# A change to a kernel

A Trainium2 kernel in Tile for eight cores. Each change is traced through the code before it is run; then its result is given, and at the end why.

## The inputs

From the reference program:

~~~python
D_MODEL = 1024
BATCH = 1
SEQ = 2048
DEPTH = 1
N_MEM = 256
MIX_WIDTH = D_MODEL
CONV_WIDTH = MIX_WIDTH // 2
CONV_GROUPS = 8
CONV_K = 3
GLA_HEADS = 4
GLA_DV = (MIX_WIDTH - CONV_WIDTH) // GLA_HEADS
GLA_DK = GLA_DV // 2
GLA_K_TOTAL = GLA_HEADS * GLA_DK
GLA_V_TOTAL = GLA_HEADS * GLA_DV
GLA_LOWRANK = 16
GLA_GATE_NORM = 16.0
GLA_CHUNK = 64
XA_HEADS = 4
XA_HEAD_DIM = D_MODEL // XA_HEADS
D_FF = 4 * D_MODEL
EPS = 1e-6
SPLITS = [CONV_WIDTH, CONV_WIDTH, CONV_WIDTH,
          GLA_K_TOTAL, GLA_K_TOTAL, GLA_V_TOTAL, GLA_V_TOTAL,
          GLA_LOWRANK, GLA_LOWRANK]
W_IN_COLS = int(sum(SPLITS))
kernel_name = "hybrid_conv_gla_memxattn_encoder_block"
_drawn_inputs = setup_float32
def setup_float32(seed: int = 0) -> dict:
    key = jax.random.key(0)
    ks = jax.random.split(key, 24)
    L, D = DEPTH, D_MODEL
    nrm = lambda k, shape, fan_in: jax.random.normal(k, shape, jnp.float32) * (fan_in ** -0.5)
    gain = lambda k, shape: 1.0 + 0.01 * jax.random.normal(k, shape, jnp.float32)
    bias = lambda k, shape: 0.1 * jax.random.normal(k, shape, jnp.float32)
    return {
        "x": jax.random.normal(ks[0], (BATCH, SEQ, D), jnp.float32),
        "mem": jax.random.normal(ks[1], (BATCH, N_MEM, D), jnp.float32),
        "mix_norm": gain(ks[2], (L, D)),
        "w_in": nrm(ks[3], (L, D, W_IN_COLS), D),
        "conv_w": nrm(ks[4], (L, CONV_K, CONV_WIDTH), CONV_K),
        "conv_norm": gain(ks[5], (L, CONV_WIDTH)),
        "w_af": nrm(ks[6], (L, GLA_LOWRANK, GLA_K_TOTAL), GLA_LOWRANK),
        "b_af": bias(ks[7], (L, GLA_K_TOTAL)),
        "w_ab": nrm(ks[8], (L, GLA_LOWRANK, GLA_K_TOTAL), GLA_LOWRANK),
        "b_ab": bias(ks[9], (L, GLA_K_TOTAL)),
        "gla_norm": gain(ks[10], (L, GLA_DV)),
        "w_out": nrm(ks[11], (L, MIX_WIDTH, D), MIX_WIDTH),
        "xa_norm": gain(ks[12], (L, D)),
        "mem_norm": gain(ks[13], (L, D)),
        "w_xq": nrm(ks[14], (L, D, D), D),
        "w_xkv": nrm(ks[15], (L, D, 2 * D), D),
        "w_xo": nrm(ks[16], (L, D, D), D),
        "mlp_norm": gain(ks[17], (L, D)),
        "w_up": nrm(ks[18], (L, D, D_FF), D),
        "w_down": nrm(ks[19], (L, D_FF, D), D_FF),
        "final_norm": gain(ks[20], (D,)),
    }
def setup_float32(seed=0):
    import zlib
    import numpy as np
    out = dict(_drawn_inputs(seed))
    spreads = {}
    factors = {'mix_norm': 4.293,
     'conv_norm': 8.0,
     'b_af': 5.133,
     'b_ab': 4.993,
     'gla_norm': 8.0,
     'xa_norm': 8.0,
     'mem_norm': 8.0,
     'mlp_norm': 7.247,
     'final_norm': 5.925}
    for name, (base, spread) in spreads.items():
        noise = np.random.default_rng([zlib.crc32(name.encode()), seed]).standard_normal(out[name].shape)
        drawn = base * np.exp(spread * noise) if base else spread * noise
        out[name] = __import__('jax').numpy.asarray(drawn.astype(out[name].dtype))
    for name, factor in factors.items():
        out[name] = (out[name] * factor).astype(out[name].dtype)
    return out
def setup_inputs():
    return {k: jnp.asarray(v).astype(jnp.bfloat16) for k, v in setup_float32(0).items()}
~~~

## The kernel

This version passes the check below. Parts that the changes do not touch are left out, as marked.

~~~python
import numpy as np
import concourse.bass as bass
import concourse.tile as tile
from concourse import mybir
from concourse.libnrt import PhysicalAddress, get_dma_mask_from_physical, logical_to_physical_core_id
BF = mybir.dt.bfloat16
F32 = mybir.dt.float32
FH = mybir.dt.float16
AF = mybir.ActivationFunctionType
OP = mybir.AluOpType
AX = mybir.AxisListType
ET = mybir.EngineType
EPS = 1e-6
# ... lines 14 to 20 stand in the diff
    nc = tc.nc
    V, S, G, PE = nc.vector, nc.scalar, nc.gpsimd, nc.tensor
    out = outs[0] if isinstance(outs, (list, tuple)) else outs
    pid = nc.partition_id()
    import ml_dtypes
    bf = ml_dtypes.bfloat16
    sidx = np.arange(128)[:, None]
    cidx = np.arange(128)[None, :]
    u16 = lambda a: np.ascontiguousarray(a).view(np.uint16)
    cst_np = np.concatenate([
        u16(np.eye(128, dtype=np.float16)), u16(np.eye(128, dtype=bf)), u16(np.ones((128, 128), dtype=bf)),
        u16(np.kron(np.eye(2), np.ones((64, 64))).astype(bf)),
        (sidx <= cidx).astype(np.uint16),
# ... lines 34 to 58 stand in the diff
        es.enter_context(tc.manual_schedule(engines={ET.PE, ET.Activation, ET.DVE, ET.Pool, ET.SP}))
# ... lines 60 to 66 stand in the diff
        ident, ones, blk1 = (ck[:, i * 128:i * 128 + 128].bitcast(BF) for i in (1, 2, 3))
        maskt = ck[:, 512:640]
# ... lines 69 to 76 stand in the diff
        def rows(ap1d):
            return ap1d.rearrange("(k p) -> k p", p=128)
        S.dma_start(out=prow[0:8, :], in_=rows(ins["mix_norm"][0]))
        wab = cst.tile([33, 512], BF, name="wab")
        V.memset(wab[:], 0.0)
        epst = cst.tile([128, 1], F32, name="epst")
        V.memset(epst[:], EPS)
        lnst = cst.tile([128, 1], F32, name="lnst")
        V.memset(lnst[:], -float(np.log(16.0)))
        S.dma_start(out=wab[0:16, 0:256], in_=ins["w_af"][0])
        S.dma_start(out=wab[16:32, 256:512], in_=ins["w_ab"][0])
        S.preload_act_table_set("natural_log_exp_and_others")
# ... lines 89 to 95 stand in the diff
                src = src.rearrange("j d -> (j d)")
# ... lines 97 to 104 stand in the diff
            t = wp.tile([128, n], BF, tag="w", name="w_" + key)
            v = t[:].rearrange("p (k n) -> p k n", k=k1 - k0)
            eng.dma_start(out=v, in_=W[key][:, k0:k1, c0:c1])
            return v
        wlr = cst.tile([128, 8, 32], BF, name="wlr")
        nc.sync.dma_start(out=wlr[:], in_=W["w_in"][:, :, 3072:3104])
        w_qk = wchunk("w_in", 0, 8, 1536, 2048)
        memt = big.tile([128, 2, 1024], BF, tag="k4", bufs=8, name="memt")
# ... lines 113 to 131 stand in the diff
        def warm_up(n):
            for i in range(n):
                PE.matmul(pw[:], lhsT=warm[:, 0:128], rhs=warm[:], start=True, stop=True)
        warm_up(9)
        gf = cst.tile([128, 64], F32, name="gf")
        g_mix, g_mem, g_conv, g_gla = gf[:, 0:8], gf[:, 12:20], gf[:, 32:36], gf[:, 36:37]
        g_xa, g_mlp = gf[:, 37:45], gf[:, 45:53]
        def sumsq(xap, n, width, on_act):
            junk = wk.tile([128, 1024], BF, tag="w2k", name="junk", bufs=6)
            ss = wk.tile([128, 1], F32, tag="ss", name="ss", bufs=4)
            if on_act:
                S.activation(junk[:n, :width], xap, AF.Square, accum_out=ss[:n])
            else:
                V.scalar_tensor_tensor(junk[:n, :width], xap, 1.0, xap, OP.mult, OP.mult, accum_out=ss[:n])
            return ss
        def rstd(ss, n, width):
            S.activation(ss[:n], ss[:n], AF.Ln, scale=1.0 / width, bias=epst[:n])
            S.activation(ss[:n], ss[:n], AF.Exp, scale=-0.5)
        def trans_T(xs):
            pa_, pb_ = psum([128, 5, 128], FH), psum([128, 3, 128], FH)
            for k in range(8):
                PE.transpose(pa_[:, k, :] if k < 5 else pb_[:, k - 5, :], xs[:, k * 128:k * 128 + 128], idh)
            return pa_, pb_
        def evac_T(p, dst, g):
            V.tensor_tensor(dst[:, 0:5, :], p[0][:], bcast(g[:, 0:5], 128), OP.mult)
            for k in range(5, 8):
                S.activation(dst[:, k, :], p[1][:, k - 5, :], AF.Copy, scale=g[:, k:k + 1])
        hT = big.tile([128, 8, 258], FH, tag="k4", bufs=8, name="hT")
        ss0 = sumsq(xt[:, 0, :], 128, 1024, True)
        ss1 = sumsq(xt[:, 1, :], 128, 1024, False)
        p_g = psum([128, 8], BF)
        PE.transpose(p_g[:], prow[:], ident[0:8, 0:8])
        V.tensor_copy(gf[:, 0:8], p_g[:])
        warm_up(5)
        rstd(ss0, 128, 1024)
        rstd(ss1, 128, 1024)
        xs_, px = [], []
        for b, ss in ((0, ss0), (1, ss1)):
            xs = wk.tile([128, 1024], FH, tag="w2k", name="xs", bufs=6)
            V.tensor_scalar(xs[:], xt[:, b, :], ss[:], None, OP.mult)
            px.append(trans_T(xs))
# ... lines 173 to 178 stand in the diff
        own = lambda k: hT[:, k, 1:257]
        full = lambda k: hT[:, k, :]
        plr = psum([32, 256])
        proj(plr[:], wlr, 0, 32, own)
        lr = big.tile([33, 256], BF, name="lr")
        V.memset(lr[32:33, :], 1.0)
        S.copy(lr[0:32, :], plr[:])
        pk = psum([128, 2, 256])
        proj(pk[:, 0, :], w_qk, 256, 128, own)
        s16 = 1.0 / 16.0
# ... lines 189 to 198 stand in the diff
        S.activation(la[:, 0, :], pz[0][:], AF.Abs)
        V.tensor_scalar(mn[:, 0, :], pz[0][:], 0.0, None, OP.min)
        S.activation(la[:, 1, :], pz[1][:], AF.Abs)
        S.activation(la[:, 0, :], la[:, 0, :], AF.Exp, scale=-1.0)
        S.activation(la[:, 1, :], la[:, 1, :], AF.Exp, scale=-1.0)
        mss[0] = sumsq(memt[:, 0, :], 128, 1024, False)
        S.activation(la[:, 0, :], la[:, 0, :], AF.Ln, bias=1.0)
        S.activation(la[:, 1, :], la[:, 1, :], AF.Ln, bias=1.0)
        for b in range(2):
            V.tensor_tensor(lah[:, b, :], mn[:, b, :], la[:, b, :], OP.subtract)
        mss[1] = sumsq(memt[:, 1, :], 128, 1024, False)
        kT = big.tile([128, 2, 256], FH, name="kT")
        qT = big.tile([128, 2, 256], FH, name="qT")
        S.copy(kT[:], pk[:])
        pq = psum([128, 2, 256])
        for t in range(2):
            proj(pq[:, t, :], w_qk, t * 128, 128, own)
        vt = big.tile([128, 2, 512], FH, name="vt")
        pv_ = [psum([128, 512]) for b in range(2)]
        def vproj(b, k0, k1):
            for k in range(k0, k1):
                PE.matmul(pv_[b][:], lhsT=hT[:, k, 1 + b * 128:129 + b * 128], rhs=w_v[:, k, :], start=(k == 0), stop=(k == 7))
        vproj(0, 0, 4)
        ppc = [psum([128, 4, 128]) for dd in range(2)]
        phs = psum([128, 8, 2])
        for dd in range(2):
            for t in range(2):
                for b in range(2):
                    fs = slice(dd * 256 + t * 128, dd * 256 + t * 128 + 128)
                    PE.matmul(ppc[dd][:, t * 2 + b, :], lhsT=lah[:, b, fs], rhs=cum[dd], start=True, stop=True)
                    PE.matmul(phs[:, dd * 4 + t * 2 + b, :], lhsT=lah[:, b, fs], rhs=halves, start=True, stop=True)
        ek = big.tile([128, 4, 256], F32, tag="k4", bufs=8, name="ek")
        eq = big.tile([128, 4, 256], F32, tag="k4", bufs=8, name="eq")
        kd = big.tile([128, 4, 256], BF, name="kd")
        qd = big.tile([128, 4, 256], BF, name="qd")
        kd8 = kd[:].rearrange("p i (b t) -> p (i b) t", b=2)
        a12 = cst.tile([128, 8, 2], F32, name="a12")
        a1, a2 = a12[:, :, 0], a12[:, :, 1]
        dcy = cst.tile([128, 8], F32, name="dcy")
        hs_ = cst.tile([128, 8, 2], F32, name="hs_")
        def edir(dst, dd, sign):
            S.activation(dst[:, dd * 2:dd * 2 + 2, :].rearrange("p a b -> p (a b)"), ppc[dd][:].rearrange("p a b -> p (a b)"),
                         AF.Exp, scale=s16 * sign * (1 - 2 * dd))
        for dd in range(2):
            edir(ek, dd, -1)
# ... lines 244 to 264 stand in the diff
        S.copy(vt[:, 0, :], pv_[0][:])
        S.copy(kdt[:, 4:8, :], pkt[1][:])
        S.copy(vt[:, 1, :], pv_[1][:])
        V.tensor_copy(kdt[:, 0:4, :], pkt[0][:])
        mT = big.tile([128, 8, 256], FH, tag="k4", bufs=8, name="mT")
# ... lines 270 to 280 stand in the diff
            edir(eq, dd, 1)
            sl = slice(dd * 2, dd * 2 + 2)
            G.tensor_tensor(qd[:, sl, :], qT[:], eq[:, sl, :], OP.mult)
        U = big.tile([128, 8, 128], F32, tag="k4", bufs=8, name="U")
        payf = big.tile([128, 264], F32, name="pay")
        pay = payf[:, 0:256].bitcast(BF)
        logd = payf[:, 256:264]
        G.memset(logd[:, 4:8], 0.0)
        V.tensor_reduce(logd[:, 0:4], hs_[:].rearrange("p (i b) h -> p i (b h)", b=2), AX.X, OP.add)
        for dd in range(2):
            pu = psum([128, 4, 128])
            for j in range(4):
                i = dd * 4 + j
                t, b = j // 2, j % 2
                for e in range(2):
                    h = t * 2 + e
                    PE.matmul(pu[e * 64:e * 64 + 64, j, :], lhsT=kdt[:, i, e * 64:e * 64 + 64],
                              rhs=vt[:, b, h * 128:h * 128 + 128], start=True, stop=True)
            usc = a2 if dd == 0 else a1
            V.tensor_tensor(U[:, dd * 4:dd * 4 + 4, :], pu[:], bcast(usc[:, dd * 4:dd * 4 + 4], 128), OP.mult)
            for t in range(2):
                i0 = dd * 4 + t * 2
# ... lines 303 to 313 stand in the diff
            fill = iter(fill)
            def step(n=3):
                for _, f in zip(range(n), fill):
                    f()
            pcu = psum([128, 258])
            proj(pcu[:], w_cu, t * 128, 128, full)
            cu = wk.tile([128, 258], FH, tag="w1k", name="cu", bufs=8)
            S.copy(cu[:], pcu[:])
            pcc = psum([128, 258])
            proj(pcc[:], w_cc, t * 128, 128, full)
            step()
            hp = wk.tile([128, 258], F32, tag="w1k", name="hp", bufs=8)
            V.tensor_tensor(hp[:], pcc[:], cu[:], OP.mult)
            step()
            acc = wk.tile([128, 256], F32, tag="w1k", name="acc", bufs=8)
            V.tensor_scalar(acc[:], hp[:, 0:256], gf[:, 20 + t:21 + t], None, OP.mult)
            step()
            V.scalar_tensor_tensor(acc[:], hp[:, 1:257], gf[:, 24 + t:25 + t], acc[:], OP.mult, OP.add)
            step()
            V.scalar_tensor_tensor(acc[:], hp[:, 2:258], gf[:, 28 + t:29 + t], acc[:], OP.mult, OP.add)
            step(99)
            pcb = psum([128, 256])
            proj(pcb[:], w_cb, t * 128, 128, own)
            if t % 2 == 0:
                conv_yc[t // 2] = wk.tile([128, 2, 256], F32, tag="w2k", name="yc", bufs=6)
            V.tensor_tensor(conv_yc[t // 2][:, t % 2, :], pcb[:], acc[:], OP.mult)
# ... lines 340 to 345 left out
        def conv_norm(h):
            yc, sq = conv_yc[h], csq[h]
            pss = psum([128, 512])
            PE.matmul(pss[:], lhsT=blk1, rhs=sq[:].rearrange("p a b -> p (a b)"), start=True, stop=True)
            l = wk.tile([128, 2, 256], F32, tag="w2k", name="rl", bufs=6)
            lf = l[:].rearrange("p a b -> p (a b)")
            S.activation(lf, pss[:], AF.Ln, scale=1.0 / 64, bias=epst[:])
            S.activation(lf, lf, AF.Exp, scale=-0.5)
            for t2 in range(2):
                t = h * 2 + t2
# ... lines 356 to 370 stand in the diff
            for t2 in range(2):
                proj(pg[:, t2, :], w_g, (h * 2 + t2) * 128, 128, own)
            e_ = wk.tile([128, 2, 256], F32, tag="w2k", name="eg", bufs=6)
            S.activation(e_[:], pg[:], AF.Exp, scale=-1.0)
            S.activation(e_[:], e_[:], AF.Ln, bias=1.0)
            S.activation(e_[:], e_[:], AF.Exp, scale=-1.0)
            V.scalar_tensor_tensor(sg[:, h * 2:h * 2 + 2, :], pg[:], g_gla, e_[:], OP.mult, OP.mult)
        po = [None, None]
        def intra(e):
            sl = slice(e * 64, e * 64 + 64)
            pa = [psum([128, 2, 2, 128]) for dd in range(2)]
            for dd in (1, 0):
                for b in range(2):
                    for t in range(2):
                        PE.matmul(pa[dd][:, b, t, :], lhsT=kd8[sl, dd * 4 + t * 2 + b, :],
                                  rhs=qd[sl, dd * 2 + t, b * 128:b * 128 + 128], start=True, stop=True)
            at = wk.tile([128, 2, 2, 128], FH, tag="w1k", name="at", bufs=8)
            S.copy(at[:], pa[1][:])
            V.copy_predicated(at[:].rearrange("p b t c -> p (b t) c"), maskt.unsqueeze(1).to_broadcast([128, 4, 128]),
                              pa[0][:].rearrange("p b t c -> p (b t) c"))
            return at
        def intra_o(e, ats):
            po[e] = psum([128, 2, 2, 128], name=f"po{e}")
            for b in range(2):
                for t in range(2):
                    h = t * 2 + e
                    first = b == 0 and t == 0
                    PE.matmul(po[e][:, t, b, :], lhsT=vt[:, b, h * 128:h * 128 + 128], rhs=ats[:, b, t, :],
                              start=first, stop=False, skip_group_check=not first)
        Sst = big.tile([128, 4, 128], F32, name="Sst")
        Sb = big.tile([128, 8, 128], BF, name="Sb")
        wgt = cst.tile([128, 32], F32, name="wgt")
        def weights():
            lall = cst.tile([128, 32], F32, name="lall")
            incl = cst.tile([128, 32], F32, name="incl")
            ld = rallf[:, :, 256:260]
            lall3 = lall[:].rearrange("p (i j) -> p i j", j=8)
            incl3 = incl[:].rearrange("p (i j) -> p i j", j=8)
            pm3 = pmt[:, 0:32].rearrange("p (i j) -> p i j", j=8)
            V.tensor_tensor(lall3, ld.rearrange("p j i -> p i j"), pm3, OP.mult)
            V.tensor_tensor_scan(incl[:], cfk[:], lall[:], 0.0, OP.mult, OP.add)
            V.tensor_tensor(lall3[:, 0:2, :], incl3[:, 0:2, 7:8].to_broadcast([128, 2, 8]), incl3[:, 0:2, :], OP.subtract)
            V.tensor_tensor(lall3[:, 2:4, :], incl3[:, 2:4, :], lall3[:, 2:4, :], OP.subtract)
            S.activation(wgt[:], lall[:], AF.Exp, scale=s16)
            V.tensor_tensor(wgt[:], wgt[:], pmt[:, 0:32], OP.mult)
        def diags(i):
            def one(n, j):
                V.tensor_scalar(dgw[:, i * 7 + n, :], idh, wgt[:, i * 8 + j:i * 8 + j + 1], None, OP.mult)
# ... lines 419 to 437 stand in the diff
                for t in range(2):
                    for dd in range(2):
                        PE.matmul(po[e][:, t, b, :], lhsT=Sb[sl, dd * 4 + t * 2 + b, :],
                                  rhs=qd[sl, dd * 2 + t, b * 128:b * 128 + 128], start=False, stop=(dd == 1),
                                  skip_group_check=not (b == 0 and t == 0))
# ... lines 443 to 446 left out
        def gla_out(e, sq):
            pof = po[e][:].rearrange("p t b c -> p (t b c)")
            pss = psum([128, 512])
            PE.matmul(pss[:], lhsT=ones, rhs=sq[:], start=True, stop=True)
            l = wk.tile([128, 512], F32, tag="w2k", name="rl", bufs=6)
            S.activation(l[:], pss[:], AF.Ln, scale=1.0 / 128, bias=epst[:])
            S.activation(l[:], l[:], AF.Exp, scale=-0.5)
            on = wk.tile([128, 2, 256], FH, tag="w1k", name="on", bufs=8)
# ... lines 455 to 471 stand in the diff
        V.tensor_copy(gf[:, 36:53], p_g[:, 0:17])
# ... lines 473 to 487 stand in the diff
        h2 = big.tile([128, 8, 256], BF, tag="k4", bufs=8, name="h2")
        sq1 = big.tile([128, 8, 256], BF, tag="k4", bufs=8, name="sq1")
        pwo = {}
        def wout_part(b, h, ks, first=False, last=False):
            bs = slice(b * 128, b * 128 + 128)
            if first:
                pwo[b, h] = psum([128, 4, 128], name=f"pwo{b}{h}")
            p = pwo[b, h]
            for m in range(4):
                mm = h * 4 + m
                if first:
                    PE.matmul(p[:, m, :], lhsT=xt[:, b, mm * 128:mm * 128 + 128], rhs=ident, start=(m == 0), stop=False,
                              skip_group_check=m > 0)
                for k in ks:
                    PE.matmul(p[:, m, :], lhsT=w_o[k // 4][:, k % 4, mm * 128:mm * 128 + 128], rhs=yT[:, k, bs],
# ... lines 503 to 516 left out
        for b in range(2):
            bs = slice(b * 128, b * 128 + 128)
            for h in range(2):
                wout_part(b, h, (5, 7), last=True)
                p = pwo[b, h]
                hs = slice(h * 4, h * 4 + 4)
                V.tensor_tensor(h2[:, hs, bs], p[:], bcast(g_xa[:, hs], 128), OP.mult)
                S.activation(sq1[:, hs, bs], p[:], AF.Square)
                S.copy(x1[:, hs, bs], p[:])
# ... lines 526 to 542 stand in the diff
                PE.matmul(pst[:, 0:1], lhsT=sq1[:, k, half(b)], rhs=ones[:, 0:1], start=(k == 0), stop=(k == 7))
            rq[b] = wk.tile([128, 2], F32, tag="rq", name="rq")
# ... lines 545 to 562 stand in the diff
            hs = slice(h2_ * 2, h2_ * 2 + 2)
            V.tensor_reduce(mx[b][:, hs], p[:], AX.X, OP.max)
            V.tensor_scalar(mx[b][:, hs], mx[b][:, hs], rq[b][:, 1:2], None, OP.mult)
            for e in range(2):
                h = h2_ * 2 + e
                S.activation(pr[b][:, h, :], p[:, e, :], AF.Exp, bias=mx[b][:, h:h + 1], scale=rq[b][:, 0:1], accum_out=sm[b][:, h:h + 1])
        def softnorm(b):
            V.reciprocal(sm[b][:], sm[b][:])
            for h in range(4):
                V.tensor_scalar(pr[b][:, h, :], pr[b][:, h, :], sm[b][:, h:h + 1], None, OP.mult)
        def pT(b):
            ppt = [psum([128, 4, 128], BF) for i in range(2)]
            prT[b] = wk.tile([128, 8, 128], BF, tag="w2k", name="prT", bufs=6)
            for h in range(4):
                for mt in range(2):
# ... lines 578 to 599 stand in the diff
            S.copy(x2b[:, hs, bs], x2[:, hs, bs])
            S.activation(sq2[:, hs, bs], x2[:, hs, bs], AF.Square)
        actt = [big.tile([128, 16, 256], BF, tag="k8" + "ab"[i], name=f"act{i}") for i in range(2)]
        def relu2(p, dst):
            ru = wk.tile([128, 512], BF, tag="w1k", name="ru", bufs=8)
            S.activation(ru[:], p[:].rearrange("p a b -> p (a b)"), AF.Relu)
            r3 = ru[:].rearrange("p (a b) -> p a b", a=p.shape[1])
            V.tensor_tensor(dst, r3, r3, OP.mult)
        upp = {}
        def up_half(c, b, m0, m1):
            if m0 == 0:
                upp[c, b] = psum([128, 4, 128], name="upp")
            p = upp[c, b]
            for m in range(m0, m1):
# ... lines 614 to 642 stand in the diff
        up_half(1, 1, 0, 4)
        for c in range(2, 8):
            for mp in range(2):
                p = psum([128, 2, 256])
                for m in range(2):
                    proj(p[:, m, :], w_up[c], (mp * 2 + m) * 128, 128, lambda k: h3[:, k, :])
                j = c * 4 + mp * 2
                relu2(p, actt[j // 16][:, j % 16:j % 16 + 2, :])
            if c == 2:
                for b in range(2):
                    pst = psum([128, 2])
                    for k in range(8):
                        PE.matmul(pst[:, 0:1], lhsT=sq2[:, k, half(b)], rhs=ones[:, 0:1], start=(k == 0), stop=(k == 7))
                    V.tensor_scalar(r2[:, b:b + 1], pst[:, 0:1], 1.0 / 1024, EPS, OP.mult, OP.add)
                    pt = psum([128, 8, 128], BF)
                    for k in range(8):
                        PE.transpose(pt[:, k, :], x2b[:, k, half(b)], ident)
                    S.copy(x2t[:, b, :], pt[:].rearrange("p a b -> p (a b)"))
                V.reciprocal(r2[:], r2[:])
        ex.close()
        fin = big.tile([128, 2, 1024], BF, tag="k4", bufs=8, name="fin")
        gat = [big.tile([128, 8, 1024], BF, tag="k16" + "ab"[b], name=f"gat{b}") for b in range(2)]
        ov = out[0].rearrange("(r b p) d -> b p r d", r=8, b=2)
        cc = es.enter_context(tc.collective(replica_groups=GROUPS, shared_outs=[gat[0][:], gat[1][:]], sems=5))
        def gather(b, parts):
            for arm in tc.SwitchCoreId([ET.Pool, ET.SP], n=512):
                me = arm.logical % 8
                dst = logical_to_physical_core_id(arm.logical % 128 - me, arm.node_id_4, trn_type="TRN2")
                pa = PhysicalAddress.from_phys(dst)
                free = get_dma_mask_from_physical(arm.pa.phys, dst)
                eng = [e for e in range(16) if free >> e & 1][:NENG]
                for c0, c1, sem in parts:
                    cc.remote_dma(gat[b][:, me, c0:c1], fin[:, b, c0:c1], remote_sem=cc.sems[sem], pid=pa.pnc,
                                  routing_id=pa.rid, dma_engine_mask=sum(1 << e for e in eng))
                if me == 0:
                    for c0, c1, sem in parts:
                        cc.wait_inc(cc.sems[sem], 8 * NENG, acquire=[gat[b][:, :, c0:c1]])
# ... lines 680 to 712 left out
~~~

## The check

Each version is built for the chip and then run in the instruction-level simulator with its race detector on. The run must end, and the outputs must be finite and agree with the reference within bounds. A version can fail by a data race, a semaphore race, a deadlock, NaN or inf, wrong values, a read of memory that it has not written, or a refusal by the build. The simulator fills memory that was never written with NaN and refuses most reads of bytes that still belong to an earlier tile. Tile gives a tile its slot at its first write; tiles of one tag take their slots in the order in which the code first writes them, while other ready work may be reordered; a deadlock over slots is found when the kernel is built. The race detector takes semaphore waits and drains, with what follows from them, as order. Queue order serves between TensorE's matmuls and transposes, except in the row-tile case below; on another engine it does not order a compute instruction's write after an earlier compute instruction's read, whatever the distance. It also counts as data races, when nothing orders them, two engines on one PSUM bank and 32-partition quadrant, reads included; two matmuls from different row tiles of one tiling mode into one bank and quadrant; and two Pool instructions in which different Q7 cores both read or both write the same 16 partitions, the cores being counted from each operand's start partition. A wait on an engine's compute instruction covers its earlier compute instructions. Most reads of SBUF or PSUM bytes last written under another tensor's name are refused, padding included.

## Change 1, to the kernel above

~~~diff
--- before.py
+++ after.py
@@ -14,7 +14,13 @@
 NENG = 8
 GROUPS = [list(range(8))]
 def input_shard_spec():
-    return {}
+    r = ("core_a", "core_b", "hbm")
+    return {
+        "x": (None, r, None),
+        "w_xkv": (None, None, r),
+        "w_xq": (None, r, None),
+        "w_xo": (None, None, r),
+    }
 def bcast(ap, n):
     return ap.unsqueeze(len(ap.shape)).to_broadcast(list(ap.shape) + [n])
 def kernel(tc, ins, outs):
@@ -34,25 +40,25 @@
         u16(((sidx <= cidx) * 1.0 - (sidx < 64)).astype(np.float16)),
         u16(((sidx < cidx) * 1.0 - (sidx < 64)).astype(np.float16)),
         u16(np.concatenate([sidx < 64, sidx >= 64], axis=1).astype(np.float16))], axis=1)
-    pm = np.zeros((8, 128, 36), np.float32)
+    pm = np.zeros((8, 128, 48), np.float32)
     for r in range(8):
         for j in range(8):
             pm[r, :, 0 + j] = j < r
             pm[r, :, 8 + j] = j < r
             pm[r, :, 16 + j] = j > r
             pm[r, :, 24 + j] = j > r
-        pm[r, 0, 32] = r > 0
-        pm[r, 1, 32] = r < 7
+            pm[r, :, 32 + j] = j == r - 1
+            pm[r, :, 40 + j] = j == r + 1
     t_cst = nc.inline_tensor(cst_np, name="cstk")
     t_pm = nc.inline_tensor(pm, name="cpm")
     x = ins["x"][0]
     mem = ins["mem"][0]
     W = {k: ins[k][0].rearrange("(k p) n -> p k n", p=128)
-         for k in ("w_in", "w_out", "w_xq", "w_xkv", "w_xo", "w_up", "w_down")}
+         for k in ("w_in", "w_out", "w_xkv", "w_xo", "w_up", "w_down")}
     from contextlib import ExitStack
     with ExitStack() as es:
         cst = es.enter_context(tc.tile_pool(name="cst", bufs=1))
-        wp = es.enter_context(tc.tile_pool(name="wp", bufs=8))
+        wp = es.enter_context(tc.tile_pool(name="wp", bufs=6))
         big = es.enter_context(tc.tile_pool(name="big", bufs=1))
         wk = es.enter_context(tc.tile_pool(name="wk", bufs=2))
         ps = es.enter_context(tc.tile_pool(name="ps", bufs=8, space=bass.MemoryType.PSUM))
@@ -60,7 +66,6 @@
         def psum(shape, dt=F32, name="bank"):
             return ps.tile(shape, dt, tag="bank", name=name)
         xt = big.tile([128, 2, 1024], BF, tag="k4", bufs=8, name="xt")
-        xh = big.tile([2, 1024], BF, name="xh")
         ck = cst.tile([128, 898], mybir.dt.uint16, name="ck")
         S.dma_start(out=ck[:], in_=t_cst[:])
         idh = ck[:, 0:128].bitcast(FH)
@@ -69,8 +74,7 @@
         cum = [ck[:, 640 + dd * 128:768 + dd * 128].bitcast(FH) for dd in range(2)]
         halves = ck[:, 896:898].bitcast(FH)
         for b in range(2):
-            nc.sync.dma_start(out=xt[:, b, :], in_=x[bass.ds(pid * 256 + b * 128, 128), :])
-        xv = x.rearrange("(r t) d -> r t d", r=8)
+            nc.sync.dma_start(out=xt[:, b, :], in_=x[b * 128:b * 128 + 128, :])
         prow = cst.tile([8, 128], BF, name="prow")
         prow2 = cst.tile([24, 128], BF, name="prow2")
         prow3 = cst.tile([17, 128], BF, name="prow3")
@@ -89,7 +93,7 @@
         off = 0
         G.dma_start(out=wab[32:33, 0:256], in_=ins["b_af"][0:1, :])
         G.dma_start(out=wab[32:33, 256:512], in_=ins["b_ab"][0:1, :])
-        pmt = cst.tile([128, 36], F32, name="pmt")
+        pmt = cst.tile([128, 48], F32, name="pmt")
         for nm, n in (("mem_norm", 8), ("conv_w", 12), ("conv_norm", 4), ("gla_norm", 1), ("xa_norm", 8), ("mlp_norm", 8)):
             src = ins[nm][0]
             if nm == "conv_w":
@@ -97,8 +101,6 @@
             G.dma_start(out=prow2[off:off + n, :] if off < 24 else prow3[off - 24:off - 24 + n, :], in_=rows(src))
             off += n
             if nm == "conv_norm":
-                G.dma_start(out=xh[0:1, :], in_=xv[bass.ds((pid + 7) % 8, 1), 255, :])
-                G.dma_start(out=xh[1:2, :], in_=xv[bass.ds((pid + 1) % 8, 1), 0, :])
                 G.dma_start(out=pmt[:], in_=t_pm[bass.ds(pid, 1), :, :].rearrange("a p f -> (a p) f"))
         def wchunk(key, k0, k1, c0, c1, eng=nc.sync):
             n = (k1 - k0) * (c1 - c0)
@@ -113,19 +115,28 @@
         nc.sync.dma_start(out=memt[:], in_=mem.rearrange("(b p) d -> p b d", p=128))
         w_v = wchunk("w_in", 0, 8, 2048, 2560)
         wkv = cst.tile([128, 8, 256], BF, name="wkv")
-        nc.sync.dma_start(out=wkv[:, :, 0:128], in_=W["w_xkv"][:, :, bass.ds(pid * 128, 128)])
-        nc.sync.dma_start(out=wkv[:, :, 128:256], in_=W["w_xkv"][:, :, bass.ds(pid * 128 + 1024, 128)])
+        nc.sync.dma_start(out=wkv[:], in_=W["w_xkv"])
         w_cu = wchunk("w_in", 0, 8, 1024, 1536)
         w_cc = wchunk("w_in", 0, 8, 512, 1024)
         w_cb = wchunk("w_in", 0, 8, 0, 512)
+        wqs = big.tile([128, 1024], BF, name="wqs")
+        nc.sync.dma_start(out=wqs[:], in_=ins["w_xq"][0])
+        wos = big.tile([128, 8, 128], BF, name="wos")
+        nc.sync.dma_start(out=wos[:], in_=W["w_xo"])
         cfk = cst.tile([128, 32], F32, name="cfk")
         V.memset(cfk[:], 1.0)
         V.memset(cfk[:, 0:32:8], 0.0)
         rallf = big.tile([128, 8, 264], F32, tag="k8a", name="rall")
         rall = rallf[:].bitcast(BF)
         kva = big.tile([128, 8, 512], FH, tag="k8b", name="kva")
+        wqk = big.tile([128, 8, 1024], BF, tag="k16a", name="wqk")
+        vwo = big.tile([128, 8, 8, 128], BF, name="vwo")
+        halg = big.tile([128, 8, 16], FH, name="halg")
         ex = ExitStack()
-        cc = ex.enter_context(tc.collective(replica_groups=GROUPS, shared_outs=[rallf[:], kva[:]], sems=2))
+        cc = ex.enter_context(tc.collective(replica_groups=GROUPS, shared_outs=[rallf[:], kva[:], halg[:], wqk[:], vwo[:]], sems=5))
+        def share(dst, src, i):
+            inc = cc.remote_dma_broadcast_einops(dst, src, remote_sem=cc.sems[i], repeat="R p f -> S p R f")
+            cc.wait_inc(cc.sems[i], inc, acquire=[dst])
         warm = cst.tile([128, 512], BF, name="warm")
         V.memset(warm[:], 0.0)
         pw = psum([128, 512])
@@ -173,6 +184,9 @@
         warm_up(5)
         for b in range(2):
             evac_T(px[b], hT[:, :, 1 + b * 128:129 + b * 128], g_mix)
+        hal = big.tile([128, 8, 2], FH, name="hal")
+        G.tensor_copy(hal[:], hT[:, :, 1:257:255])
+        share(halg[:], hal[:].rearrange("p k s -> p (k s)"), 2)
         def proj(p_ap, w, c0, n, rhs, nk=8):
             for k in range(nk):
                 PE.matmul(p_ap, lhsT=w[:, k, c0:c0 + n], rhs=rhs(k), start=(k == 0), stop=(k == nk - 1))
@@ -189,10 +203,9 @@
         pz = [psum([128, 512]) for b in range(2)]
         for b in range(2):
             PE.matmul(pz[b][:], lhsT=lr[:, b * 128:b * 128 + 128], rhs=wab[:], start=True, stop=True)
-        gw = big.tile([128, 8, 512], F32, tag="k16a", name="gw")
+        gw = wp.tile([128, 4, 512], F32, tag="w", name="gw")
         la, mn = gw[:, 0:2, :], gw[:, 2:4, :]
-        dgw = gw[:, 4:8, :].rearrange("p a b -> p (a b)").bitcast(FH).rearrange("p (j c) -> p j c", c=128)
-        lah = big.tile([128, 2, 512], FH, name="lah")
+        lah = big.tile([128, 2, 512], FH, tag="u2", name="lah")
         proj(pk[:, 1, :], w_qk, 384, 128, own)
         mss = [None, None]
         V.tensor_scalar(mn[:, 1, :], pz[1][:], 0.0, None, OP.min)
@@ -244,21 +257,17 @@
             V.tensor_tensor(kd[:, dd * 2:dd * 2 + 2, :], kT[:], ek[:, dd * 2:dd * 2 + 2, :], OP.mult)
         S.copy(hs_[:], phs[:])
         S.activation(a12[:], hs_[:], AF.Exp, scale=s16)
-        ssh = sumsq(xh[:], 2, 1024, True)
         rstd(mss[0], 128, 1024)
         rstd(mss[1], 128, 1024)
-        rstd(ssh, 2, 1024)
         mxs = []
         for b in range(2):
             xs = wk.tile([128, 1024], FH, tag="w2k", name="xs", bufs=6)
             V.tensor_scalar(xs[:], memt[:, b, :], mss[b][:], None, OP.mult)
             mxs.append(xs)
         V.tensor_tensor(dcy[:], a1, a2, OP.mult)
-        xhs = big.tile([2, 1024], FH, name="xhs")
-        V.tensor_scalar(xhs[:], xh[:], ssh[:2], pmt[0:2, 32:33], OP.mult, OP.mult)
         vproj(0, 4, 8)
         vproj(1, 0, 8)
-        kdt = big.tile([128, 8, 128], BF, name="kdt")
+        kdt = big.tile([128, 8, 128], BF, tag="v2", name="kdt")
         pkt = [psum([128, 4, 128], BF) for dd in range(2)]
         for i in range(8):
             PE.transpose(pkt[i // 4][:, i % 4, :], kd8[:, i, :], ident)
@@ -270,11 +279,7 @@
         p_g = psum([128, 24], BF)
         PE.transpose(p_g[:], prow2[:], ident[0:24, 0:24])
         pm_ = [trans_T(mxs[0])]
-        p_h = psum([128, 8, 2], FH)
-        for k in range(8):
-            PE.transpose(p_h[:, k, :], xhs[:, k * 128:k * 128 + 128], idh[0:2, 0:2])
         V.tensor_copy(gf[:, 12:36], p_g[:])
-        V.tensor_tensor(hT[:, :, 0:258:257], p_h[:], bcast(g_mix, 2), OP.mult)
         S.activation(qT[:], pq[:], AF.Copy, scale=0.125)
         evac_T(pm_[0], mT[:, :, 0:128], g_mem)
         for dd in range(2):
@@ -303,11 +308,15 @@
                 near, far = (i0, i0 + 1) if dd == 0 else (i0 + 1, i0)
                 o = (dd * 2 + t) * 128
                 V.scalar_tensor_tensor(pay[:, o:o + 128], U[:, near, :], dcy[:, far:far + 1], U[:, far, :], OP.mult, OP.add)
-        inc = cc.remote_dma_broadcast_einops(rallf[:], payf[:], remote_sem=cc.sems[0], repeat="R p f -> S p R f")
-        cc.wait_inc(cc.sems[0], inc, acquire=[rallf[:]])
-        w_g = wchunk("w_in", 0, 8, 2560, 3072, G)
+        share(rallf[:], payf[:], 0)
         pm_.append(trans_T(mxs[1]))
         evac_T(pm_[1], mT[:, :, 128:256], g_mem)
+        hgv = halg[:].rearrange("p r (k s) -> p s k r", s=2)
+        hsel = big.tile([128, 2, 8, 8], F32, name="hsel")
+        for sd in range(2):
+            V.tensor_tensor(hsel[:, sd], hgv[:, 1 - sd], pmt[:, 32 + sd * 8:40 + sd * 8].unsqueeze(1).to_broadcast([128, 8, 8]), OP.mult)
+        with nc.allow_low_precision(reason="one nonzero term"):
+            V.tensor_reduce(hT[:, :, 0:258:257].rearrange("p k s -> p s k"), hsel[:], AX.X, OP.add)
         yT = big.tile([128, 8, 256], FH, tag="k4", bufs=8, name="yT")
         conv_yc = [None, None]
         def conv_mm(t, fill=()):
@@ -356,15 +365,39 @@
                 V.scalar_tensor_tensor(yT[:, t, :], yc[:, t2, :], g_conv[:, t:t + 1], l[:, t2, :], OP.mult, OP.mult)
         def mem_kv():
             kv = big.tile([128, 512], FH, name="kv")
-            pkm = psum([128, 512])
-            proj(pkm[:, 0:256], wkv, 0, 128, lambda k: mT[:, k, :])
-            for b in range(2):
-                for k in range(8):
-                    PE.matmul(pkm[:, 256 + b * 128:384 + b * 128], lhsT=mT[:, k, b * 128:b * 128 + 128], rhs=wkv[:, k, 128:256],
-                              start=(k == 0), stop=(k == 7))
-            S.copy(kv[:], pkm[:])
-            inc = cc.remote_dma_broadcast_einops(kva[:], kv[:], remote_sem=cc.sems[1], repeat="R p f -> S p R f")
-            cc.wait_inc(cc.sems[1], inc, acquire=[kva[:]])
+            pkm = psum([128, 2, 256])
+            for t in range(2):
+                proj(pkm[:, t, :], wkv, t * 128, 128, lambda k: mT[:, k, :])
+            S.copy(kv[:], pkm[:].rearrange("p t m -> p (t m)"))
+            share(kva[:], kv[:], 1)
+        kT_ = lambda j: kva[:, j // 2, (j % 2) * 256:(j % 2) * 256 + 256]
+        vT_ = lambda j, mt: kva[:, 4 + j // 2, (j % 2) * 256 + mt * 128:(j % 2) * 256 + mt * 128 + 128]
+        wqT = big.tile([128, 8, 128], BF, name="wqT")
+        def wq_T():
+            p = psum([128, 8, 128], BF)
+            for k in range(8):
+                PE.transpose(p[:, k, :], wqs[:, k * 128:k * 128 + 128], ident)
+            S.copy(wqT[:], p[:])
+        def fold_qk():
+            o = big.tile([128, 1024], BF, tag="u2", name="wqko")
+            for hp in range(2):
+                p = psum([128, 2, 256])
+                for e in range(2):
+                    for kk in range(2):
+                        j = (hp * 2 + e) * 2 + kk
+                        PE.matmul(p[:, e, :], lhsT=wqT[:, j, :], rhs=kT_(j), start=(kk == 0), stop=(kk == 1))
+                S.copy(o[:, hp * 512:hp * 512 + 512], p[:].rearrange("p a b -> p (a b)"))
+            share(wqk[:], o[:], 3)
+        def fold_vo():
+            o = big.tile([128, 8, 128], BF, tag="v2", name="vwoo")
+            for hp in range(2):
+                p = psum([128, 4, 128])
+                for i in range(4):
+                    h, mt = hp * 2 + i // 2, i % 2
+                    for kk in range(2):
+                        PE.matmul(p[:, i, :], lhsT=vT_(h * 2 + kk, mt), rhs=wos[:, h * 2 + kk, :], start=(kk == 0), stop=(kk == 1))
+                S.copy(o[:, hp * 4:hp * 4 + 4, :], p[:])
+            share(vwo[:].rearrange("p r t n -> p r (t n)"), o[:].rearrange("p t n -> p (t n)"), 4)
         sg = big.tile([128, 4, 256], FH, name="sg")
         def gate(h):
             pg = psum([128, 2, 256])
@@ -419,19 +452,25 @@
             return [lambda n=n, j=j: one(n, j) for n, j in enumerate(range(0, 7) if i < 2 else range(1, 8))]
         pS = []
         def combine():
-            p = psum([128, 4, 128])
-            pS.append(p)
-            for i in range(4):
-                for n, j in enumerate(range(0, 7) if i < 2 else range(1, 8)):
-                    PE.matmul(p[:, i, :], lhsT=dgw[:, i * 7 + n, :], rhs=rall[:, j, i * 128:i * 128 + 128],
-                              start=(n == 0), stop=(n == 6))
-        def states(i):
-            dd = i // 2
+            for dd in range(2):
+                p = psum([128, 2, 128])
+                pS.append(p)
+                for t in range(2):
+                    i = dd * 2 + t
+                    for n, j in enumerate(range(0, 7) if i < 2 else range(1, 8)):
+                        PE.matmul(p[:, t, :], lhsT=dgw[:, i * 7 + n, :], rhs=rall[:, j, i * 128:i * 128 + 128],
+                                  start=(n == 0), stop=(n == 6))
+        def states(dd):
             ssc = a1 if dd == 0 else a2
-            n0, n1 = (i * 2, i * 2 + 1) if dd == 0 else (i * 2 + 1, i * 2)
-            V.scalar_tensor_tensor(Sst[:, i, :], pS[0][:, i, :], dcy[:, n0:n0 + 1], U[:, n0, :], OP.mult, OP.add)
-            S.activation(Sb[:, n0, :], pS[0][:, i, :], AF.Copy, scale=ssc[:, n0:n0 + 1])
-            S.activation(Sb[:, n1, :], Sst[:, i, :], AF.Copy, scale=ssc[:, n1:n1 + 1])
+            for t in range(2):
+                i = dd * 2 + t
+                n0 = i * 2 if dd == 0 else i * 2 + 1
+                V.scalar_tensor_tensor(Sst[:, i, :], pS[dd][:, t, :], dcy[:, n0:n0 + 1], U[:, n0, :], OP.mult, OP.add)
+            for t in range(2):
+                i = dd * 2 + t
+                n0, n1 = (i * 2, i * 2 + 1) if dd == 0 else (i * 2 + 1, i * 2)
+                S.activation(Sb[:, n0, :], pS[dd][:, t, :], AF.Copy, scale=ssc[:, n0:n0 + 1])
+                V.tensor_scalar(Sb[:, n1, :], Sst[:, i, :], ssc[:, n1:n1 + 1], None, OP.mult)
         def inter(e):
             sl = slice(e * 64, e * 64 + 64)
             for b in range(2):
@@ -455,17 +494,20 @@
             V.tensor_tensor(on[:].rearrange("p a b -> p (a b)"), pof, l[:], OP.mult)
             V.tensor_tensor(yT[:, 4 + e:8:2, :], on[:], sg[:, e:4:2, :], OP.mult)
         conv_mm(0)
-        conv_mm(1)
         mem_kv()
-        w_o = [wchunk("w_out", 0, 4, 0, 1024, G), wchunk("w_out", 4, 8, 0, 1024, G)]
+        w_g = wchunk("w_in", 0, 8, 2560, 3072, G)
+        w_o = [wchunk("w_out", 0, 4, 0, 1024, G)]
         gfin = cst.tile([128, 1024], BF, name="gfin")
         G.dma_start(out=gfin[:], in_=ins["final_norm"][:].unsqueeze(0).to_broadcast([128, 1024]))
-        w_q2 = [wchunk("w_xq", 0, 8, 512 * i, 512 * i + 512, G) for i in range(2)]
-        w_xo = [wchunk("w_xo", 0, 8, 512 * i, 512 * i + 512, G) for i in range(2)]
+        dgt = wp.tile([128, 28, 128], FH, tag="w", name="dgt")
+        dgw = dgt[:]
+        w_o.append(wchunk("w_out", 4, 8, 0, 1024))
         w_up = [wchunk("w_up", 0, 8, 512 * i, 512 * i + 512) for i in range(8)]
         w_dn = [wchunk("w_down", 4 * i, 4 * i + 4, 0, 1024) for i in range(8)]
+        conv_mm(1)
         conv_sq(0)
         weights()
+        wq_T()
         conv_mm(2, diags(0) + diags(1))
         p_g = psum([128, 18], BF)
         PE.transpose(p_g[:, 0:17], prow3[:], ident[0:17, 0:17])
@@ -473,15 +515,17 @@
         conv_norm(0)
         conv_mm(3, diags(2) + diags(3))
         at0 = intra(0)
+        at1 = intra(1)
         conv_sq(1)
+        fold_qk()
         gate(0)
         combine()
-        for i in range(4):
-            states(i)
-        at1 = intra(1)
-        gate(1)
+        fold_vo()
+        states(0)
+        states(1)
         conv_norm(1)
         intra_o(0, at0)
+        gate(1)
         intra_o(1, at1)
         xx = big.tile([128, 16, 256], F32, tag="k16b", name="xx")
         x1, x2 = xx[:, 0:8, :], xx[:, 8:16, :]
@@ -526,17 +570,10 @@
         x2b = big.tile([128, 8, 256], BF, tag="k4", bufs=8, name="x2b")
         h3 = big.tile([128, 8, 256], BF, tag="k4", bufs=8, name="h3")
         sq2 = big.tile([128, 8, 256], BF, tag="k4", bufs=8, name="sq2")
-        oT = big.tile([128, 8, 256], BF, tag="k4", bufs=8, name="oT")
-        q2 = big.tile([128, 8, 256], BF, tag="k4", bufs=8, name="q2")
         x2t = big.tile([128, 2, 1024], BF, tag="k4", bufs=8, name="x2t")
         r2 = cst.tile([128, 2], F32, name="r2")
         rq, pr, mx, sm, psc, ppt, prT = {}, {}, {}, {}, {}, {}, {}
         half = lambda b: slice(b * 128, b * 128 + 128)
-        def xq(b, h):
-            p = psum([128, 4, 128])
-            for m in range(4):
-                proj(p[:, m, :], w_q2[h], m * 128, 128, lambda k: h2[:, k, half(b)])
-            S.copy(q2[:, h * 4:h * 4 + 4, half(b)], p[:])
         def stat(b):
             pst = psum([128, 2])
             for k in range(8):
@@ -545,18 +582,17 @@
             S.activation(rq[b][:, 1:2], pst[:, 0:1], AF.Ln, scale=1.0 / 1024, bias=epst[:])
             S.activation(rq[b][:, 0:1], rq[b][:, 1:2], AF.Exp, scale=-0.5, bias=lnst[:])
             V.tensor_scalar(rq[b][:, 1:2], rq[b][:, 0:1], -1.0, None, OP.mult)
-        def scores(b, h2_, soft=True):
-            if h2_ == 0:
+        def scores(b, h2_, k0=0, k1=8):
+            if h2_ == 0 and k0 == 0:
                 pr[b] = wk.tile([128, 4, 256], BF, tag="w2k", name="pr", bufs=6)
                 mx[b] = wk.tile([128, 4], F32, tag="mx", name="mx")
                 sm[b] = wk.tile([128, 4], F32, tag="sm", name="sm")
-            p = psum([128, 2, 256])
-            psc[b, h2_] = p
-            for e in range(2):
-                h = h2_ * 2 + e
-                for t in range(2):
-                    PE.matmul(p[:, e, :], lhsT=q2[:, h * 2 + t, half(b)], rhs=kva[:, h * 2 + t, 0:256], start=(t == 0), stop=(t == 1))
-            if soft:
+            if k0 == 0:
+                psc[b, h2_] = psum([128, 2, 256])
+            p = psc[b, h2_][:].rearrange("p a b -> p (a b)")
+            for k in range(k0, k1):
+                PE.matmul(p, lhsT=h2[:, k, half(b)], rhs=wqk[:, k, h2_ * 512:h2_ * 512 + 512], start=(k == 0), stop=(k == 7))
+            if k1 == 8:
                 softmax(b, h2_)
         def softmax(b, h2_):
             p = psc[b, h2_]
@@ -578,22 +614,16 @@
                     PE.transpose(ppt[h // 2][:, (h % 2) * 2 + mt, :], pr[b][:, h, mt * 128:mt * 128 + 128], ident)
             for i in range(2):
                 V.tensor_copy(prT[b][:, i * 4:i * 4 + 4, :], ppt[i][:])
-        def pv(b):
-            for hh in range(2):
-                p = psum([128, 4, 128])
-                for m in range(4):
-                    j = hh * 4 + m
-                    for mt in range(2):
-                        PE.matmul(p[:, m, :], lhsT=kva[:, j, 256 + mt * 128:384 + mt * 128], rhs=prT[b][:, (j // 2) * 2 + mt, :],
-                                  start=(mt == 0), stop=(mt == 1))
-                if hh == 0:
-                    S.copy(oT[:, hh * 4:hh * 4 + 4, half(b)], p[:])
-                else:
-                    V.tensor_copy(oT[:, hh * 4:hh * 4 + 4, half(b)], p[:])
-        def xo(b, h):
-            p = psum([128, 4, 128])
-            for m in range(4):
-                proj(p[:, m, :], w_xo[h], m * 128, 128, lambda k: oT[:, k, half(b)])
+        pxo = {}
+        def xo(b, h, m0=0, m1=4):
+            if m0 == 0:
+                pxo[b, h] = psum([128, 4, 128], name="pxo")
+            p = pxo[b, h]
+            for m in range(m0, m1):
+                for k in range(8):
+                    PE.matmul(p[:, m, :], lhsT=vwo[:, h * 4 + m, k, :], rhs=prT[b][:, k, :], start=(k == 0), stop=(k == 7))
+            if m1 < 4:
+                return
             hs, bs = slice(h * 4, h * 4 + 4), half(b)
             V.tensor_tensor(x2[:, hs, bs], p[:], x1[:, hs, bs], OP.add)
             V.tensor_tensor(h3[:, hs, bs], x2[:, hs, bs], bcast(g_mlp[:, hs], 128), OP.mult)
@@ -614,29 +644,22 @@
                 proj(p[:, m, :], w_up[c], m * 128, 128, lambda k: h3[:, k, half(b)])
             if m1 == 4:
                 relu2(p, actt[0][:, c * 4:c * 4 + 4, half(b)])
-        xq(0, 0)
         stat(0)
-        xq(0, 1)
-        xq(1, 0)
         scores(0, 0)
         scores(0, 1)
+        stat(1)
+        scores(1, 0)
         softnorm(0)
-        xq(1, 1)
-        scores(1, 0, False)
-        stat(1)
+        scores(1, 1, 0, 4)
         pT(0)
-        scores(1, 1, False)
-        softmax(1, 0)
-        softmax(1, 1)
-        pv(0)
+        scores(1, 1, 4, 8)
         softnorm(1)
         xo(0, 0)
+        xo(0, 1, 0, 3)
         pT(1)
-        xo(0, 1)
-        pv(1)
-        up_half(0, 0, 0, 2)
+        xo(0, 1, 3, 4)
         xo(1, 0)
-        up_half(0, 0, 2, 4)
+        up_half(0, 0, 0, 4)
         xo(1, 1)
         up_half(1, 0, 0, 4)
         up_half(0, 1, 0, 4)
~~~

### Trace

1. The diff, hunk by hunk.
 - Shards: `x` arrives as 256 rows, `w_xkv` as 256 columns, `w_xq` as 128 rows, `w_xo` as 128 columns.
 - `pm` is widened to 48 columns with one-hot neighbour masks. `wp` goes from 8 to 6 slots of tag "w".
 - `xh` is removed, `xt` is loaded by local rows, `pmt` becomes [128, 48], and the halo row loads go.
 - New tiles `wqs`, `wos`, `wqk` (k16a), `vwo` and `halg`. The first collective has 5 semaphores, and `share` is added.
 - `hal` is copied from `hT` by Pool and shared on semaphore 2.
 - `gw` moves to tag "w" with 4 blocks, `lah` to tag "u2", `kdt` to tag "v2". `dgw` is no longer part of `gw`.
 - The old halo norm and its transposes go; `hsel` and a reduce fill the two edge columns.
 - `mem_kv` is rewritten; `wq_T`, `fold_qk` and `fold_vo` are added.
 - `combine` and `states` use one bank per direction.
 - The weight loads are reordered, with a new `dgt` of tag "w". `conv_mm(1)` moves after them.
 - Attention drops `xq` and `pv`; `scores` and `xo` use the folded weights, and the tail order changes.

2. Halo. `G.tensor_copy(hal[:], hT[:, :, 1:257:255])` reads columns 1 and 256, both written by `evac_T`. Both operands are in SBUF, which Pool may read. `hgv[:, 1 - sd]` for sd=0 takes the last token, s=1, from the core with `j == r - 1`; for sd=1 it takes the first token from `j == r + 1`. Core 0 has no left neighbour, so its mask is all zero and column 0 becomes 0, as the old `r > 0` factor gave. `0:258:257` names columns 0 and 257, which `full` reads first in `conv_mm(0)`, later in the code. The fp16 reduce is inside `allow_low_precision`. This closes.

3. Folded K. Each core holds 256 columns of `w_xkv`, so cores 0 to 3 hold K blocks 0..7 and cores 4 to 7 hold V. `kT_(j)` reads core j//2, half j%2: j=0 is core 0 at 0:256, j=3 is core 1 at 256:512, j=7 is core 3 at 256:512. `vT_(7, 1)` reads core 7 at 384:512. `wqT[:, j, :]` is the transposed 128-row shard, so the product is [own input rows, memory], and head h lands at columns h*256. `wqk[:, k, h2_*512:...]` pairs row block k with `h2[:, k, ...]`. The indices agree.

4. Folded V. `fold_vo` has `lhsT` as [v column, memory] and `wos` as [v column, own 128 outputs], giving `o[:, h*2+mt, :]`. After the share, `vwo[:, h * 4 + m, k, :]` is output block h*4+m and memory block k, matching `prT[b][:, k, :]`, which `pT` orders as head*2+mt. This closes too.

5. PSUM. `scores(1, 1, 0, 4)` leaves a group open while `pT(0)` transposes into tiles of their own. In `xo(0, 1, 0, 3)` every output block is finished before the next `start`. The Trainium skill's PSUM page says that a `first_mm` clears bits and not data, so finished blocks in the bank keep their sums. No group is interrupted there.

6. Other shared slots. `wqko` takes the u2 slot after `lah`, whose last readers are the cumulative matmuls before `U`. `vwoo` takes v2 after `kdt`, last read by the `pu` matmuls. Both predecessors are dead before `fold_qk` and `fold_vo` in code order. `wqk` in k16a gives way to `gat0` after the scores. These orders follow the code.

7. Tag "w", now six slots. First writes at the start: `w_qk`, `w_v`, `w_cu`, `w_cc`, `w_cb` by loads, then `gw` by ScalarE or VectorE. That fills 6 of 6. Sizes are 8192 B each; `gw` is 4*512*4 = 8192 B and `dgt` 28*128*2 = 7168 B, so they fit. `w_g` can take the slot of `w_qk`, dead after `pq`. `w_o[0]` can take that of `w_v`, dead after `vproj(1, 0, 8)`. One more slot becomes free, that of `gw`, dead once `lah` is made. `w_cu`, `w_cc` and `w_cb` stay live through `conv_mm(3, ...)`.

8. Question: does `dgt` get the slot of `gw`? It is declared by `dgt = wp.tile([128, 28, 128], FH, tag="w", name="dgt")`, ahead of `w_o.append(wchunk("w_out", 4, 8, 0, 1024))`. But a slot goes with the first write, not with the declaration. `dgw = dgt[:]` only makes a view. The first write to `dgt` is in `one`: `V.tensor_scalar(dgw[:, i * 7 + n, :], idh, ...)`. `diags` only returns lambdas, and they run in `step()` of `conv_mm(2, diags(0) + diags(1))`. `weights()` writes `wgt`, `lall` and `incl`, not `dgw`.

9. So the code order of first writes after `gw` is: `w_g` (7th), `w_o[0]` (8th), `w_o[1]` (9th), `w_up[0..7]` (10th to 17th), `w_dn[0..7]` (18th to 25th), then `dgt` (26th). Each `wchunk` issues its `dma_start` on the spot, so these writes all precede `conv_mm(2)` in the code. `w_o[1]` takes the last free slot of `w_qk`, `w_v` and `gw`. `w_up[0]` then needs one of `w_cu`, `w_cc`, `w_cb`, `w_g`, `w_o[0]`, `w_o[1]` to be released.

10. Following the waits. `dgt`, the 26th, with six slots needs 20 earlier tiles released. The tiles written before it number 25, so releases must include many of `w_up` and `w_dn`. `w_up` is released only after its `up_half` or `proj` in the MLP, which reads `h3`. `h3` needs `x2`, which needs `x1` from `wout_part`, which reads `yT` blocks 4 to 7 from `gla_out`. Those need `inter`, which reads `Sb` from `states`, which reads `pS` from `combine`, which reads `lhsT=dgw[:, i * 7 + n, :]`. The diagonal writes thus wait for the MLP, and the MLP waits for the diagonals.

11. Could another order escape? Tiles of one tag are first written in code order, so `dgt` cannot overtake `w_up[0]`. Nor can VectorE's queue run past the diagonals: `manual_schedule` fixes its order, and `combine` needs all 28. The first half of the cycle is tight already: `w_cu` is free only after `conv_mm(3, ...)`, whose own convolution work on VectorE follows diagonals queued in `conv_mm(2, ...)`. In the kernel before, `dgw` lay inside `gw` in k16a and had no part in this tag, so the removed arrangement took the cycle away with it.

12. Remaining: space changes by about +16 (`vwo`) and +6 (`wqs`, `wos`, `wqT`) KiB against -16 (`wp`) and -4 (`xh`, `xhs`) KiB, with about 1 KiB of small tiles; the growth is small. The collective's `sems=5` matches indices 0 to 4, each used once by `share`.

13. Weighing. The data path of the halo and folded weights holds as printed. The slot cycle on tag "w" is certain on every schedule, and it is met when the kernel is built, before any simulation. The forecast is a deadlock over slots.

Verdict before the run: it deadlocks (chance of passing: 5 in 100).

### Result

The version deadlocked.

~~~text
concourse.bass_interp.DeadlockException: Deadlock detected!
Tile bank_739 (needed by I-745, InstMatmult from kernel.py::418) is waiting for a slot of tag 'bank' (without tag= or offset=, a tile's tag is its name) of pool 'ps' (bufs=8); all of that tag's slots are held by bank_639, bank_668, bank_679, bank_682, bank_689, bank_700, bank_729, bank_740.
Tile w_w_up_546 (needed by I-547, InstDMACopy from kernel.py::109) is waiting for a slot of tag 'w' of pool 'wp' (bufs=6); all of that tag's slots are held by w_w_in_531, w_w_out_533, w_w_out_538, w_w_up_540, w_w_up_542, w_w_up_544.
If the tiles on a line above must be live at the same time, raise bufs= for their tag or give some of them another tag.
Core 0, ins I-549, InstDMACopy from kernel.py::109 deadlocked waiting for instruction I-547, InstDMACopy from kernel.py::109 to start in instruction I-549
Core 0, ins I-551, InstDMACopy from kernel.py::109 deadlocked waiting for instruction I-549, InstDMACopy from kernel.py::109 to start in instruction I-551
Core 0, ins I-567, InstDMACopy from kernel.py::109 deadlocked waiting for instruction I-565, InstDMACopy from kernels/tile_own_1
~~~

## Trying a fix

Steps 8 to 10 found this fault. In the message `w_w_up_546` waits while `w_g`, both halves of `w_o` and three `w_up` tiles hold tag 'w'; `dgt` comes behind it. The `bank_739` line follows from VectorE stalled at the diagonals. `dgt` must be first written before those loads.

~~~diff
--- before.py
+++ after.py
@@ -502,7 +502,4 @@
         dgt = wp.tile([128, 28, 128], FH, tag="w", name="dgt")
         dgw = dgt[:]
-        w_o.append(wchunk("w_out", 4, 8, 0, 1024))
-        w_up = [wchunk("w_up", 0, 8, 512 * i, 512 * i + 512) for i in range(8)]
-        w_dn = [wchunk("w_down", 4 * i, 4 * i + 4, 0, 1024) for i in range(8)]
         conv_mm(1)
         conv_sq(0)
@@ -510,4 +507,7 @@
         wq_T()
         conv_mm(2, diags(0) + diags(1))
+        w_o.append(wchunk("w_out", 4, 8, 0, 1024))
+        w_up = [wchunk("w_up", 0, 8, 512 * i, 512 * i + 512) for i in range(8)]
+        w_dn = [wchunk("w_down", 4 * i, 4 * i + 4, 0, 1024) for i in range(8)]
         p_g = psum([128, 18], BF)
         PE.transpose(p_g[:, 0:17], prow3[:], ident[0:17, 0:17])
~~~

`dgt` becomes the ninth tile and gets a slot from `w_qk`, `w_v` or `gw`. `w_o[1]`, `w_up[0]` and `w_up[1]` then take the convolution weights' slots after the matmuls of `conv_mm(3)`, and `w_up[2]` follows `combine`. No space is added. Every later load waits only for earlier work. The risk left is a fault in the folded attention or the new shares that the deadlock hid, which the printed indices do not suggest. Chance of passing: 74 in 100.

The patched version deadlocked.

~~~text
concourse.bass_interp.DeadlockException: Deadlock detected!
Tile w_w_down_675 (needed by I-676, InstDMACopy from kernel.py::109) is waiting for a slot of tag 'w' of pool 'wp' (bufs=6); all of that tag's slots are held by w_w_down_663, w_w_down_665, w_w_down_667, w_w_down_669, w_w_down_671, w_w_down_673.
If the tiles on a line above must be live at the same time, raise bufs= for their tag or give some of them another tag.
Core 0, ins I-678, InstDMACopy from kernel.py::109 deadlocked waiting for instruction I-676, InstDMACopy from kernel.py::109 to start in instruction I-678
Core 0, ins I-1840, InstMatmult from kernel.py::713 deadlocked waiting for instruction I-676, InstDMACopy from kernel.py::109 to complete in instruction I-1840
Core 0, ins I-1841, InstMatmult from kernel.py::713 deadlocked waiting for instruction I-676, InstDMACopy from kernel.py::109 to complete in instruction I-1841
[cut]
~~~

### A second try, on top of the first

The first fault is gone: every `w_up` load now gets a slot, and a second fault that it hid shows. `w_w_down_675` (I-676) is the seventh `w_dn` tile, and six earlier `w_dn` tiles hold all of tag 'w'. I-678 is the eighth load. I-1840, a matmul in left-out code, waits for I-676, so the down projection likely reads all eight tiles before it releases any. The line at fault is `bufs=6`, formerly 8. Eight slots would add 16 KiB, while the printed tiles at six already sum to about 204 of 208 KiB usable. A repair can house two `w_dn` tiles elsewhere. `vwo` is 16 KiB, exactly two, and is dead after `xo(1, 1)`. The load must follow that call in the code, or it would take the slot before `vwo`.

~~~diff
--- before.py
+++ after.py
@@ -131,5 +131,5 @@
         kva = big.tile([128, 8, 512], FH, tag="k8b", name="kva")
         wqk = big.tile([128, 8, 1024], BF, tag="k16a", name="wqk")
-        vwo = big.tile([128, 8, 8, 128], BF, name="vwo")
+        vwo = big.tile([128, 8, 8, 128], BF, tag="k16c", name="vwo")
         halg = big.tile([128, 8, 16], FH, name="halg")
         ex = ExitStack()
@@ -509,5 +509,5 @@
         w_o.append(wchunk("w_out", 4, 8, 0, 1024))
         w_up = [wchunk("w_up", 0, 8, 512 * i, 512 * i + 512) for i in range(8)]
-        w_dn = [wchunk("w_down", 4 * i, 4 * i + 4, 0, 1024) for i in range(8)]
+        w_dn = [wchunk("w_down", 4 * i, 4 * i + 4, 0, 1024) for i in range(6)]
         p_g = psum([128, 18], BF)
         PE.transpose(p_g[:, 0:17], prow3[:], ident[0:17, 0:17])
@@ -662,4 +662,7 @@
         up_half(0, 0, 0, 4)
         xo(1, 1)
+        wdl = big.tile([128, 8, 1024], BF, tag="k16c", name="wdl")
+        nc.sync.dma_start(out=wdl[:], in_=W["w_down"][:, 24:32, :])
+        w_dn += [wdl[:, 0:4, :], wdl[:, 4:8, :]]
         up_half(1, 0, 0, 4)
         up_half(0, 1, 0, 4)
~~~

Six `w_dn` tiles fit tag 'w' once the `w_up` tiles are released, and `wdl` takes the slot of `vwo` after the last `xo` matmul, so no load waits for later work. The space total is unchanged. `rallf` already gives its slot to `act0` in the same way before `ex.close()`. The risks are how left-out code indexes `w_dn`, and wrong values or a race in the folded path, which neither run reached. Chance of passing: 77 in 100.

The patched version passed the check.

The run confirms that both slot waits are gone and the values agree; the patched version was not run on a chip. The patch cures both faults. It gives up `w_o[1]` loading before `conv_mm(1)` in the code, and two `w_dn` blocks now wait for `vwo`. Try 1's "Every later load waits only for earlier work" is false for the last two `w_dn` loads. Try 2's "must follow that call" is too strict: following `vwo`'s share, in `fold_vo`, suffices. Its reading of the down projection guessed at left-out lines.

## Why change 1 failed

Two rules decide the case. Tiles of one tag are first written in code order, and a tile's place in that order is its first write, not its `wp.tile(...)` call. This comes from the check's description. In the original kernel `dgw` lay inside `gw` in k16a, outside tag "w", so no weight load could stand ahead of the diagonals.

The second rule is that a tag needs as many slots as it has tiles that must be live together. Eight `w_dn` tiles do not fit six slots. The run of the first patch shows this alone: with `dgt` written before the loads, the `w_up` loads pass and the seventh `w_dn` load stops. Eight slots in `wp` had covered it before the change. The readers of `w_dn` are not printed. The pass shows that six tiles in the tag and two blocks in another buffer are enough.

On a chip. The build stops while the instructions are being ordered, so no program exists and nothing reaches a chip.

The trace in hindsight. The forecast was right. Steps 8 to 10 decided it.

Step 11 is false where it calls the first half of the cycle "tight already". `w_cu` is free only after `conv_mm(3, ...)`, but the VectorE work there does not hold it: the readers of `w_cu`, `w_cc` and `w_cb` are TensorE matmuls, and the message shows three `w_up` tiles in slots, so all three had been released. The closing link is the one of step 10. The last clause of step 11 is misleading: the removed arrangement had kept `dgw` out of the tag, and removing it made the cycle.

The trace did not foresee the PSUM bank line, which is gone from the printed part of the next message. It also missed the second fault: step 7 checked sizes and the early tiles of the six slots, but not how many `w_dn` tiles are live at once. The halo and folded-weight indices of steps 2 to 4 are borne out by the patched version, which keeps those lines.

To carry over. When a tile joins a tag that weight loads rotate through, place it by its first write, not by its `tile()` call, and check whether enough of the tiles written before it can be released without it. When `bufs` is cut, count also the tiles of the tag that must be live together at every later phase.
